# A change to a kernel

A Trainium2 kernel in Tile for eight cores. Each change is traced through the code before it is run; then its result is given, and at the end why.

## The inputs

From the reference program:

~~~python
D_MODEL = 2048
BATCH = 1
SEQ = 512
DEPTH = 1
CHUNK = 64
N_META = 16
SSM_WIDTH = D_MODEL // 2
SSM_GROUP = 16
SSM_GROUPS = SSM_WIDTH // SSM_GROUP
SSM_STATE = 64
SB_WIDTH = D_MODEL // 2
SB_HEADS = 8
SB_HEAD_DIM = SB_WIDTH // SB_HEADS
Q_BLOCK = 128
IN_WIDTH = 2 * SSM_WIDTH + 4 * SB_WIDTH
DEEPNORM_ALPHA = (2.0 * DEPTH) ** 0.25
DEEPNORM_BETA = (8.0 * DEPTH) ** -0.25
LN_EPS = 1e-5
DT_MIN = 1e-3
DT_MAX = 1e-1
kernel_name = "hybrid_s5_stickbreaking_gated_deepnorm"
~~~

The reference program's inputs, by name, type and shape, before any split over the cores:

~~~text
x: bfloat16 [1, 512, 2048]
meta_tokens: bfloat16 [16, 2048]
w_in: bfloat16 [1, 2048, 6144]
ssm_lambda_re: bfloat16 [1, 64, 64]
ssm_lambda_im: bfloat16 [1, 64, 64]
ssm_log_dt: bfloat16 [1, 64]
ssm_b_re: bfloat16 [1, 64, 64, 16]
ssm_b_im: bfloat16 [1, 64, 64, 16]
ssm_c_re: bfloat16 [1, 64, 16, 64]
ssm_c_im: bfloat16 [1, 64, 16, 64]
ssm_d: bfloat16 [1, 64, 16]
w_glu: bfloat16 [1, 1024, 2048]
b_glu: bfloat16 [1, 2048]
w_branch_ssm: bfloat16 [1, 1024, 2048]
w_branch_sb: bfloat16 [1, 1024, 2048]
w_gate: bfloat16 [1, 2048, 4096]
b_gate: bfloat16 [1, 4096]
w_out: bfloat16 [1, 2048, 2048]
ln_gain: bfloat16 [1, 2048]
ln_bias: bfloat16 [1, 2048]
~~~

## The kernel

This version passes the check below. Parts that the changes do not touch are left out, as marked.

~~~python
import math
import concourse.bass as bass
from concourse import mybir
BF = mybir.dt.bfloat16
F32 = mybir.dt.float32
AF = mybir.ActivationFunctionType
OP = mybir.AluOpType
ALL = ("core_a", "core_b", "hbm")
ALPHA = 2.0 ** 0.25
EPS = 1e-5
TWO_PI = 2.0 * math.pi
C1 = 6.28125
C2 = 0.0019350051879882812
C3 = TWO_PI - C1 - C2
MAGIC = 12582912.0
PI_SAFE = 3.1415925
NCH = 65
def input_shard_spec():
    return {
        "x": (None, None, ALL),
        "meta_tokens": (None, ALL),
        "ssm_lambda_re": (None, ALL, None),
# ... lines 23 to 35 left out
def kernel(tc, ins, outs):
# ... lines 37 to 40 left out
    V, S, G, PE, SP = nc.vector, nc.scalar, nc.gpsimd, nc.tensor, nc.sync
    groups = [list(range(8))]
    with (
        tc.sbuf_pool(name="wt", bufs=1) as wt,
        tc.sbuf_pool(name="ac", bufs=1) as ac,
        tc.sbuf_pool(name="tm", bufs=2) as tm,
        tc.psum_pool(name="mm", bufs=4) as mm,
        tc.psum_pool(name="aux", bufs=4) as aux,
    ):
        z_all = ac.tile([128, 8, 512], BF, name="z_all")
        s_all = ac.tile([128, 8, 512], BF, name="s_all")
        o_all = ac.tile([128, 8, 512], BF, name="o_all")
        xT = ac.tile([128, 8, 2, 528], BF, name="xT")
        xpiece = [(c, a, b) for c in range(2) for a, b in ((0, 272), (272, 528))]
        shared = [z_all, s_all, o_all]
        cc_guard = tc.collective(replica_groups=groups, shared_outs=[t[:] for t in [*shared, xT]], sems=len(shared) + 4)
        cc = cc_guard.__enter__()
        if True:
            sem_of = {id(t): s for t, s in zip(shared, cc.sems)}
            def allgather(dst, src):
                s = sem_of[id(dst)]
                inc = cc.remote_dma_broadcast_einops(dst[:], src, remote_sem=s, repeat="R p f -> S p R f")
                cc.wait_inc(s, inc, acquire=[dst[:]])
            pid = nc.partition_id()
            ms = tc.manual_schedule(engines={mybir.EngineType.DVE, mybir.EngineType.Pool, mybir.EngineType.PE, mybir.EngineType.Activation, mybir.EngineType.SP})
            ms.__enter__()
            pp_guard = tc.sbuf_pool(name="pp", bufs=1)
            pp = pp_guard.__enter__()
            ident = ac.tile([128, 128], BF, name="ident")
            G.memset(ident[:], 0.0)
            G.affine_select(
                out=ident[:], in_=ident[:], compare_op=OP.not_equal, fill=1.0, base=0, pattern=[[-1, 128]],
                channel_multiplier=1,
            )
            swp = ac.tile([128, 128], BF, name="swp")
            V.tensor_copy(swp[:, 0:64], ident[:, 64:128])
            V.tensor_copy(swp[:, 64:128], ident[:, 0:64])
            sgn = ac.tile([128, 1], F32, name="sgn")
            V.memset(sgn[0:64], 1.0)
            V.memset(sgn[64:128], -1.0)
            zero = ac.tile([128, 528], BF, name="zero")
            V.memset(zero[:], 0.0)
            blk = ac.tile([128, 8, 16], BF, name="blk")
# ... lines 84 to 92 left out
            emask = [ac.tile([128, 1], F32, name=f"emask{e}") for e in range(2)]
# ... lines 94 to 98 left out
            nio = ac.tile([128, NCH], F32, name="nio")
            G.iota(nio[:], pattern=[[1, NCH]], base=0, channel_multiplier=0, allow_small_or_imprecise_dtypes=True)
            xc = ac.tile([128, 4, 256], BF, name="xc")
            mt_sb = ac.tile([16, 256], BF, name="mt_sb")
            w6 = [(pp if i in (0, 2, 3) else wt).tile([128, 16, 128], BF, name=f"w6_{i}") for i in range(6)]
            def load_w6(i, c):
                SP.dma_start(
                    out=w6[i][:].rearrange("p (r c) n -> p r c n", c=2)[:, :, c, :],
                    in_=w_in[0, :, bass.ds(pid * 128 + i * 1024, 128)].rearrange(
                        "(r c p) n -> p r c n", p=128, c=2
                    )[:, :, c, :],
                )
            xv = x[0].rearrange("(t p) d -> p t d", p=128)
            nat = pp.tile([23, 128], BF, name="nat")
            ldt = ac.tile([128, 8], BF, name="ldt")
            bs1 = pp.tile([128, 8, 16], BF, name="bs1")
            bs2 = pp.tile([128, 8, 16], BF, name="bs2")
            cn1 = pp.tile([128, 128], BF, name="cn1")
            cn2 = pp.tile([128, 128], BF, name="cn2")
            br = ins["ssm_b_re"][0].rearrange("g p c -> p g c")
            bi = ins["ssm_b_im"][0].rearrange("g p c -> p g c")
            cr = ins["ssm_c_re"][0].rearrange("g c p -> (g c) p")
            ci = ins["ssm_c_im"][0].rearrange("g c p -> (g c) p")
            for hf in range(2):
                SP.dma_start(out=xc[:, 2 * hf : 2 * hf + 2, :], in_=xv[:, 2 * hf : 2 * hf + 2, :])
            S.dma_start(out=mt_sb[:], in_=ins["meta_tokens"][:, :])
            S.dma_start(out=nat[0:8, 0:64], in_=ins["ssm_lambda_re"][0])
            S.dma_start(out=nat[8:16, 0:64], in_=ins["ssm_lambda_im"][0])
            S.dma_start(out=ldt[:], in_=ins["ssm_log_dt"][0].partition_broadcast(128))
            S.dma_start(out=nat[22:23, :], in_=ins["ssm_d"].rearrange("o g c -> o (g c)"))
            S.dma_start(
                out=nat[16:18, :],
                in_=ins["b_glu"].rearrange("o (i c) -> (o i) c", i=2)[:, bass.ds(pid * 128, 128)],
            )
            for i in range(2):
                S.dma_start(
                    out=nat[18 + 2 * i : 20 + 2 * i, :],
                    in_=ins["b_gate"][0, bass.ds(pid * 256 + i * 2048, 256)].rearrange("(h p) -> h p", p=128),
                )
# ... lines 138 to 147 left out
            load_w6(2, 0)
            load_w6(3, 0)
            for i in (0, 2, 3):
                load_w6(i, 1)
            load_w6(4, 0)
            load_w6(4, 1)
            load_w6(5, 0)
            load_w6(5, 1)
            load_w6(1, 0)
            load_w6(1, 1)
            wg = wt.tile([128, 16, 2, 256], BF, name="wg")
            for i in range(2):
                for hk in range(2):
                    SP.dma_start(
                        out=wg[:, 8 * hk : 8 * hk + 8, i, :],
                        in_=ins["w_gate"][
                            0, hk * 1024 : hk * 1024 + 1024, bass.ds(pid * 256 + i * 2048, 256)
                        ].rearrange("(k p) c -> p k c", p=128),
                    )
            wl = wt.tile([128, 8, 2, 128], BF, name="wl")
# ... lines 168 to 172 left out
            wbb = wt.tile([128, 8, 256], BF, name="wbb")
            SP.dma_start(out=wbb[:], in_=ins["w_branch_sb"][0].rearrange("(k p) c -> p k c", p=128))
            wbs = wt.tile([128, 8, 256], BF, name="wbs")
            SP.dma_start(out=wbs[:], in_=ins["w_branch_ssm"][0].rearrange("(k p) c -> p k c", p=128))
            wo = wt.tile([128, 16, 256], BF, name="wo")
            SP.dma_start(out=wo[:], in_=ins["w_out"][0].rearrange("(k p) c -> p k c", p=128))
            gain = ac.tile([128, 256], BF, name="gain")
            SP.dma_start(out=gain[:], in_=ins["ln_gain"][0].partition_broadcast(128))
            beta = ac.tile([128, 256], BF, name="beta")
            SP.dma_start(out=beta[:], in_=ins["ln_bias"][0].partition_broadcast(128))
            mine = ac.tile([128, 2, 528], BF, name="mine")
            warm = aux.tile([128, 512], F32, name="aux", tag="aux")
            def warm_up(n):
                for _ in range(n):
                    PE.matmul(warm[:], lhsT=zero[:, 0:128], rhs=zero[:, 0:512], start=True, stop=True)
            warm_up(5)
            for i, (c, a, b) in enumerate(xpiece):
                pxt = aux.tile([128, 528], BF, name="aux", tag="aux")
                if a == 0:
                    PE.transpose(pxt[:, 0:16], mt_sb[:, c * 128 : (c + 1) * 128], ident[0:16, 0:16])
                for t in range(2 * (i % 2), 2 * (i % 2) + 2):
                    PE.transpose(
                        pxt[:, 16 + t * 128 : 144 + t * 128], xc[:, t, c * 128 : (c + 1) * 128], ident[:]
                    )
                V.tensor_copy(mine[:, c, a:b], pxt[:, a:b])
            for i, (c, a, b) in enumerate(xpiece):
                s = cc.sems[len(shared) + i]
                inc = cc.remote_dma_broadcast_einops(
                    xT[:, :, c, a:b], mine[:, c, a:b], remote_sem=s, repeat="R p f -> S p R f"
                )
                cc.wait_inc(s, inc, acquire=[xT[:, :, c, a:b]])
            pu = mm.tile([128, 512], F32, name="mm", tag="mm")
            pq = mm.tile([128, 512], F32, name="mm", tag="mm")
            pk = mm.tile([128, 512], F32, name="mm", tag="mm")
            pm = mm.tile([128, 3, 16], F32, name="mm", tag="mm")
            WT = [ac.tile([128, 8, 128], BF, name=f"WT{e}") for e in range(2)]
            CP = ac.tile([128, 8, 8, 32], BF, name="CP")
            V.memset(CP[:], 0.0)
            MT = ac.tile([128, 8, 128], BF, name="MT")
            COS = ac.tile([128, 8, NCH], F32, name="COS")
            SSIN = ac.tile([128, 8, NCH], F32, name="SSIN")
            RD = ac.tile([128, 8, NCH], F32, name="RD")
            W = pp.tile([128, 8, 128], BF, name="W")
            X1b = pp.tile([128, 128], BF, name="X1b")
            CW = pp.tile([128, 8, 128], BF, name="CW")
            par = ac.tile([128, 23], F32, name="par")
            hbias = ac.tile([128, 5], F32, name="hbias")
            def small(name, n=8):
                return ac.tile([128, n], F32, name=name)
            hpi = ac.tile([128, 1], F32, name="hpi")
            V.memset(hpi[:], math.pi / 2)
            def to_nearest(k, v, scale):
                V.tensor_scalar(k, v, scale, MAGIC, OP.mult, OP.add)
                V.tensor_scalar(k, k, -MAGIC, None, OP.add)
            def prep():
                pt = aux.tile([128, 24], BF, name="aux", tag="aux")
                PE.transpose(pt[:, 0:23], nat[:], ident[0:23, 0:23])
                V.tensor_copy(par[:], pt[:, 0:23])
                LR, LI = par[:, 0:8], par[:, 8:16]
                V.tensor_scalar(hbias[:], par[:, 17:22], 0.5, None, OP.mult)
                DT = small("DT")
                S.activation(DT[:], ldt[:], AF.Exp)
                pc = aux.tile([128, 2, 128], BF, name="aux", tag="aux")
                PE.transpose(pc[:, 0, :], cn1[:], ident[:])
                PE.transpose(pc[:, 1, :], cn2[:], ident[:])
                Y1 = pp.tile([128, 8, 16], F32, name="Y1")
                Y2 = pp.tile([128, 8, 16], F32, name="Y2")
                V.tensor_scalar(Y1[:].rearrange("p g c -> p (g c)"), pc[:, 0, :], sgn[:], None, OP.mult)
                V.tensor_scalar(Y2[:].rearrange("p g c -> p (g c)"), pc[:, 1, :], -1.0, None, OP.mult)
# ... lines 242 to 267 left out
                ra = pp.tile([128, 8, NCH], F32, name="ra")
                ka = pp.tile([128, 8, NCH], F32, name="ka")
# ... lines 270 to 284 left out
                PR = ac.tile([128, 9, 8], F32, name="PR")
                PI = ac.tile([128, 9, 8], F32, name="PI")
# ... lines 287 to 302 left out
                ta = ac.tile([128, 4, 8], F32, name="ta")
                tb = ac.tile([128, 4, 8], F32, name="tb")
# ... lines 305 to 314 left out
                X1 = ac.tile([128, 8, 16], F32, name="X1")
                X2 = pp.tile([128, 8, 16], F32, name="X2")
                xt = pp.tile([128, 8, 16], F32, name="xt")
# ... lines 318 to 326 left out
                wa = pp.tile([128, 8, 8, 16], F32, name="wa")
                wb = pp.tile([128, 8, 8, 16], F32, name="wb")
# ... lines 329 to 340 left out
                ca = pp.tile([128, 8, 9, 16], F32, name="ca")
                cb = pp.tile([128, 8, 9, 16], F32, name="cb")
# ... lines 343 to 354 left out
                for e in range(2):
# ... lines 356 to 361 left out
                yield
                S.activation(SSIN[0:64], ra[0:64], AF.Sin, scale=2.0 * PI_SAFE)
                S.activation(SSIN[64:128], ra[64:128], AF.Sin, scale=-2.0 * PI_SAFE)
                S.activation(COS[:], ka[:], AF.Sin, scale=-TWO_PI, bias=hpi[:])
                yield
            steps = prep()
            next(steps)
            warm_up(6)
            for _ in range(4):
                next(steps)
            for i, (c, a, b) in enumerate(xpiece):
                t0 = 256 * (i % 2)
                for p, wi in ((pu, 0), (pq, 2), (pk, 3)):
                    for r in range(8):
                        PE.matmul(
                            p[:, t0 : t0 + 256], lhsT=w6[wi][:, 2 * r + c, :], rhs=xT[:, r, c, 16 + t0 : 272 + t0],
                            start=(i == 0 and r == 0), stop=(i == 3 and r == 7), skip_group_check=True,
                        )
            def meta(i, wi):
                for k in range(16):
                    PE.matmul(
                        pm[:, i, :], lhsT=w6[wi][:, k, :], rhs=xT[:, k // 2, k % 2, 0:16], start=k == 0, stop=k == 15
                    )
            u_sb = ac.tile([128, 528], BF, name="u_sb")
            q_sb = ac.tile([128, 512], BF, name="q_sb")
            k_sb = ac.tile([128, 528], BF, name="k_sb")
            S.activation(u_sb[:, 16:528], pu[:], AF.Copy)
            meta(0, 0)
            S.activation(u_sb[:, 0:16], pm[:, 0, :], AF.Copy)
            meta(1, 3)
            S.activation(q_sb[:], pq[:], AF.Copy)
            S.activation(k_sb[:, 16:528], pk[:], AF.Copy)
            S.activation(k_sb[:, 0:16], pm[:, 1, :], AF.Copy)
            pp_guard.__exit__(None, None, None)
            lp_guard = tc.sbuf_pool(name="lp", bufs=1, reuse_waits="tile")
            lp = lp_guard.__enter__()
            def proj(wslice):
                p = mm.tile([128, 512], F32, name="mm", tag="mm")
                for k in range(16):
                    PE.matmul(p[:], lhsT=wslice(k), rhs=xT[:, k // 2, k % 2, 16:528], start=k == 0, stop=k == 15)
                return p
            meta(2, 4)
            pv = proj(lambda k: w6[4][:, k, :])
            vT = lp.tile([128, 640], BF, name="vT")
            G.memset(vT[:, 528:640], 0.0)
            S.activation(vT[:, 16:528], pv[:], AF.Copy, scale=2.0)
            S.activation(vT[:, 0:16], pm[:, 2, :], AF.Copy, scale=2.0)
            for hf in range(2):
                pw = aux.tile([128, 4, 128], BF, name="aux", tag="aux")
# ... lines 411 to 414 left out
            for hf in range(2):
                pr = aux.tile([128, 4, 128], F32, name="aux", tag="aux")
# ... lines 417 to 424 left out
            V.scalar_tensor_tensor(MT[:, 0, :], ident[:], par[:, 22:23], MT[:, 0, :], OP.mult, OP.add)
            uv = u_sb[:].rearrange("p (n j) -> p n j", j=8)
            Sb = ac.tile([128, 8, NCH], BF, name="Sb")
            g0 = ac.tile([128, 8, NCH], F32, name="g0")
            g1 = ac.tile([128, 8, NCH], F32, name="g1")
            for q in range(4):
                s_ = aux.tile([128, 2, NCH], F32, name="aux", tag="aux")
# ... lines 432 to 439 left out
            py = mm.tile([128, 64, 8], F32, name="mm", tag="mm")
# ... lines 441 to 445 left out
            for hf in range(2):
                sw = aux.tile([128, 4, NCH], F32, name="aux", tag="aux")
# ... lines 448 to 454 left out
            Pt = ac.tile([128, 8, 64], BF, name="Pt")
            Qt = ac.tile([128, 8, 64], BF, name="Qt")
            V.tensor_tensor(Qt[:], g1[:, :, 1:NCH], SSIN[:, :, 1:NCH], OP.mult)
            V.tensor_tensor(Pt[:], g1[:, :, 1:NCH], COS[:, :, 1:NCH], OP.mult)
            tts = []
            att = lp.tile([128, 1344], F32, name="att")
            a0 = 0
            for i in range(4):
                K = 144 + 128 * i
# ... lines 464 to 466 left out
                for c0 in range(0, K, 264):
# ... lines 468 to 470 left out
                    pz = aux.tile([128, 512], F32, name="aux", tag="aux")
# ... lines 472 to 480 left out
            pg = proj(lambda k: w6[5][:, k, :])
            tg2 = lp.tile([128, 512], F32, name="tg2", tag="tga")
            S.activation(tg2[:], pg[:], AF.Tanh, scale=0.5)
            ph = aux.tile([128, 8, 64], F32, name="aux", tag="aux")
            PE.matmul(ph[:], lhsT=swp[:], rhs=Qt[:], start=True, stop=False)
            PE.matmul(ph[:], lhsT=ident[:], rhs=Pt[:], start=False, stop=True)
            Hb = ac.tile([128, 8, 64], BF, name="Hb")
            S.activation(Hb[:], ph[:], AF.Copy)
            v_sb = lp.tile([128, 5, 128], BF, name="v_sb")
            pvt = aux.tile([128, 5, 128], BF, name="aux", tag="aux")
            for b in range(5):
                PE.transpose(pvt[:, b, :], vT[:, b * 128 : (b + 1) * 128], ident[:])
            S.activation(v_sb[:], pvt[:], AF.Copy)
            sgb = lp.tile([128, 512], F32, name="sgb", tag="tgb")
            V.scalar_tensor_tensor(sgb[:], tg2[:], 1.0, pg[:], OP.add, OP.mult)
            pg1 = proj(lambda k: w6[1][:, k, :])
            tg1 = lp.tile([128, 512], F32, name="tg1", tag="tga")
            S.activation(tg1[:], pg1[:], AF.Tanh, scale=0.5)
            for j in range(8):
                for g in range(8):
                    q = g // 2
                    PE.matmul(
                        py[32 * q : 32 * q + 32, :, j], lhsT=CP[:, g, j, :], rhs=Hb[:, g, :], start=False,
                        stop=(g % 2 == 1), skip_group_check=True, tile_position=(0, 32 * q),
                    )
            z_sb = ac.tile([128, 512], BF, name="z_sb")
            S.activation(z_sb[:], py[:].rearrange("p n j -> p (n j)"), AF.Gelu_apprx_tanh)
            allgather(z_all, z_sb[:])
            sgs = lp.tile([128, 512], F32, name="sgs")
            V.scalar_tensor_tensor(sgs[:], tg1[:], 1.0, pg1[:], OP.add, OP.mult)
            gt = [[None, None], [None, None]]
            def gate(i, h):
                p = proj(lambda k: wg[:, k, i, h * 128 : (h + 1) * 128])
                g_ = lp.tile([128, 512], F32, name=f"gt{i}{h}")
                S.activation(g_[:], p[:], AF.Tanh, scale=0.5, bias=hbias[:, 1 + 2 * i + h : 2 + 2 * i + h])
                gt[i][h] = g_
            po = mm.tile([128, 512], F32, name="mm", tag="mm")
            ats = []
            for i in range(4):
                K = 144 + 128 * i
# ... lines 521 to 523 left out
                it = tm.tile([128, 529], F32, name="att_i")
# ... lines 525 to 529 left out
                at = lp.tile([128, nb * 128], BF, name=f"att_a{i}")
# ... lines 531 to 533 left out
            gate(0, 0)
            for i in range(4):
                nb = i + 2
                at = ats[i]
                pat = aux.tile([128, 5, 128], BF, name="aux", tag="aux")
                for b in range(nb):
                    PE.transpose(pat[:, b, :], at[:, b * 128 : (b + 1) * 128], ident[:])
                aT = tm.tile([128, 5, 128], BF, name="att_aT")
                S.activation(aT[:, 0:nb, :], pat[:, 0:nb, :], AF.Copy)
                if i == 1:
                    gate(0, 1)
                for b in range(nb):
                    PE.matmul(
                        po[:, i * 128 : (i + 1) * 128], lhsT=v_sb[:, b, :], rhs=aT[:, b, :], start=b == 0,
                        stop=b == nb - 1,
                    )
            ob = lp.tile([128, 512], BF, name="ob")
            V.tensor_tensor(ob[:], po[:], sgb[:], OP.mult)
            allgather(o_all, ob[:])
            pb = mm.tile([128, 512], F32, name="mm", tag="mm")
            for r in range(8):
                PE.matmul(pb[:], lhsT=wl[:, r, 1, :], rhs=z_all[:, r, :], start=r == 0, stop=r == 7)
            tB = lp.tile([128, 512], F32, name="tB", tag="tga")
            S.activation(tB[:], pb[:], AF.Tanh, scale=0.5, bias=hbias[:, 0:1])
            V.scalar_tensor_tensor(tB[:], tB[:], 1.0, sgs[:], OP.add, OP.mult)
            pa = mm.tile([128, 512], F32, name="mm", tag="mm")
            for r in range(8):
                PE.matmul(pa[:], lhsT=wl[:, r, 0, :], rhs=z_all[:, r, :], start=r == 0, stop=r == 7)
            s_sb = lp.tile([128, 512], BF, name="s_sb")
            V.scalar_tensor_tensor(s_sb[:], pa[:], par[:, 16:17], tB[:], OP.add, OP.mult)
            allgather(s_all, s_sb[:])
            gate(1, 0)
            gate(1, 1)
            m2 = [lp.tile([128, 512], F32, name=f"m2_{h}") for h in range(2)]
            def branch_sb(c0, c1):
                for h in range(2):
                    p = mm.tile([128, 512], F32, name="mm", tag="mm")
                    for r in range(8):
                        PE.matmul(
                            p[:, 0 : c1 - c0], lhsT=wbb[:, r, h * 128 : (h + 1) * 128], rhs=o_all[:, r, c0:c1],
                            start=r == 0, stop=r == 7,
                        )
                    V.scalar_tensor_tensor(
                        m2[h][:, c0:c1], gt[1][h][:, c0:c1], 1.0, p[:, 0 : c1 - c0], OP.add, OP.mult
                    )
            pieces = [(0, 256), (256, 384), (384, 512)]
            mx = [lp.tile([128, 2, c1 - c0], BF, name=f"mx{c0}") for c0, c1 in pieces]
            m_all = [lp.tile([128, 8, 2, c1 - c0], BF, name=f"m_all{c0}") for c0, c1 in pieces]
            st_all = [lp.tile([128, 8, 6], F32, name=f"st_all{i}") for i in range(4)]
            f_all = [lp.tile([128, 8, 256], BF, name=f"f_all{i}") for i in range(4)]
            shared2 = [*m_all, *st_all, *f_all]
            cc_guard.__exit__(None, None, None)
            with tc.collective(replica_groups=groups, shared_outs=[t[:] for t in shared2], sems=len(shared2)) as cc:
                sem_of.update({id(t): s for t, s in zip(shared2, cc.sems)})
                def branch_ssm(i):
                    c0, c1 = pieces[i]
                    n = c1 - c0
                    for h in range(2):
                        p = mm.tile([128, 512], F32, name="mm", tag="mm")
# ... lines 593 to 597 left out
                        t_ = tm.tile([128, 256], F32, name="m1")
# ... lines 599 to 604 left out
                    )
                    cc.wait_inc(s, inc, acquire=[m_all[i][:]])
                branch_sb(0, 256)
                branch_ssm(0)
# ... lines 609 to 611 left out
                epst = lp.tile([128, 1], F32, name="epst")
                V.memset(epst[:], EPS / (ALPHA * ALPHA))
                hh = att[:, 0:1024].rearrange("p (t c) -> p t c", t=4)
                fin = lp.tile([128, 4, 256], BF, name="fin")
                def finish(t):
                    mv = tm.tile([128, 2], F32, name="mv")
                    V.bn_aggr(mv[:], st_all[t][:].rearrange("p r s -> p (r s)"))
                    rs = tm.tile([128, 1], F32, name="rs")
                    S.activation(rs[:], mv[:, 1:2], AF.Sqrt, bias=epst[:])
                    n_ = tm.tile([128, 256], F32, name="nrm")
# ... lines 622 to 628 left out
                for t in range(4):
                    i = next(j for j, (c0, c1) in enumerate(pieces) if c0 <= 128 * t < c1)
                    o0 = 128 * t - pieces[i][0]
                    p = mm.tile([128, 512], F32, name="mm", tag="mm")
# ... lines 633 to 639 left out
                    bst = tm.tile([128, 6], F32, name="bst")
# ... lines 641 to 648 left out
~~~

## The check

Each version is built for the chip and then run in the instruction-level simulator with its race detector on. The run must end, and the outputs must be finite and agree with the reference within bounds. A version can fail by a data race, a semaphore race, a deadlock, NaN or inf, wrong values, a read of memory that it has not written, or a refusal by the build. The simulator fills memory that was never written with NaN and refuses most reads of bytes that still belong to an earlier tile. Tile gives a tile its slot at its first write; tiles of one tag take their slots in the order in which the code first writes them, while other ready work may be reordered; a deadlock over slots is found when the kernel is built.

## Change 1, to the kernel above

~~~diff
--- before.py
+++ after.py
@@ -44,8 +44,9 @@
         tc.sbuf_pool(name="wt", bufs=1) as wt,
         tc.sbuf_pool(name="ac", bufs=1) as ac,
         tc.sbuf_pool(name="tm", bufs=2) as tm,
-        tc.psum_pool(name="mm", bufs=4) as mm,
-        tc.psum_pool(name="aux", bufs=4) as aux,
+        tc.psum_pool(name="mm", bufs=3) as mm,
+        tc.psum_pool(name="aux", bufs=3) as aux,
+        tc.psum_pool(name="px", bufs=1) as px,
     ):
         z_all = ac.tile([128, 8, 512], BF, name="z_all")
         s_all = ac.tile([128, 8, 512], BF, name="s_all")
@@ -66,6 +67,8 @@
             ms.__enter__()
             pp_guard = tc.sbuf_pool(name="pp", bufs=1)
             pp = pp_guard.__enter__()
+            zero = ac.tile([128, 528], BF, name="zero")
+            V.memset(zero[:], 0.0)
             ident = ac.tile([128, 128], BF, name="ident")
             G.memset(ident[:], 0.0)
             G.affine_select(
@@ -78,8 +81,6 @@
             sgn = ac.tile([128, 1], F32, name="sgn")
             V.memset(sgn[0:64], 1.0)
             V.memset(sgn[64:128], -1.0)
-            zero = ac.tile([128, 528], BF, name="zero")
-            V.memset(zero[:], 0.0)
             blk = ac.tile([128, 8, 16], BF, name="blk")
             G.memset(blk[:], 1.0)
             G.affine_select(
@@ -109,7 +110,8 @@
                     )[:, :, c, :],
                 )
             xv = x[0].rearrange("(t p) d -> p t d", p=128)
-            nat = pp.tile([23, 128], BF, name="nat")
+            nat = pp.tile([17, 128], BF, name="nat")
+            natb = pp.tile([6, 128], BF, name="natb")
             ldt = ac.tile([128, 8], BF, name="ldt")
             bs1 = pp.tile([128, 8, 16], BF, name="bs1")
             bs2 = pp.tile([128, 8, 16], BF, name="bs2")
@@ -119,22 +121,21 @@
             bi = ins["ssm_b_im"][0].rearrange("g p c -> p g c")
             cr = ins["ssm_c_re"][0].rearrange("g c p -> (g c) p")
             ci = ins["ssm_c_im"][0].rearrange("g c p -> (g c) p")
-            for hf in range(2):
-                SP.dma_start(out=xc[:, 2 * hf : 2 * hf + 2, :], in_=xv[:, 2 * hf : 2 * hf + 2, :])
+            wg = wt.tile([128, 16, 2, 256], BF, name="wg")
+            def load_wg(i, c):
+                SP.dma_start(
+                    out=wg[:].rearrange("p (r c) i n -> p r c i n", c=2)[:, :, c, i, :],
+                    in_=ins["w_gate"][0, :, bass.ds(pid * 256 + i * 2048, 256)].rearrange(
+                        "(r c p) n -> p r c n", p=128, c=2
+                    )[:, :, c, :],
+                )
+            S.dma_start(out=xc[:, 0:2, :], in_=xv[:, 0:2, :])
             S.dma_start(out=mt_sb[:], in_=ins["meta_tokens"][:, :])
+            S.dma_start(out=xc[:, 2:4, :], in_=xv[:, 2:4, :])
             S.dma_start(out=nat[0:8, 0:64], in_=ins["ssm_lambda_re"][0])
             S.dma_start(out=nat[8:16, 0:64], in_=ins["ssm_lambda_im"][0])
             S.dma_start(out=ldt[:], in_=ins["ssm_log_dt"][0].partition_broadcast(128))
-            S.dma_start(out=nat[22:23, :], in_=ins["ssm_d"].rearrange("o g c -> o (g c)"))
-            S.dma_start(
-                out=nat[16:18, :],
-                in_=ins["b_glu"].rearrange("o (i c) -> (o i) c", i=2)[:, bass.ds(pid * 128, 128)],
-            )
-            for i in range(2):
-                S.dma_start(
-                    out=nat[18 + 2 * i : 20 + 2 * i, :],
-                    in_=ins["b_gate"][0, bass.ds(pid * 256 + i * 2048, 256)].rearrange("(h p) -> h p", p=128),
-                )
+            S.dma_start(out=nat[16:17, :], in_=ins["ssm_d"].rearrange("o g c -> o (g c)"))
             V.tensor_copy(nat[0:16, 64:128], nat[0:16, 0:64])
             load_w6(0, 0)
             SP.dma_start(out=cn1[:, 0:64], in_=cr)
@@ -145,31 +146,29 @@
             SP.dma_start(out=bs1[64:128], in_=bi)
             SP.dma_start(out=bs2[0:64], in_=bi)
             SP.dma_start(out=bs2[64:128], in_=br)
-            load_w6(2, 0)
-            load_w6(3, 0)
-            for i in (0, 2, 3):
+            load_wg(0, 0)
+            load_w6(0, 1)
+            SP.dma_start(
+                out=natb[0:2, :],
+                in_=ins["b_glu"].rearrange("o (i c) -> (o i) c", i=2)[:, bass.ds(pid * 128, 128)],
+            )
+            for i in range(2):
+                SP.dma_start(
+                    out=natb[2 + 2 * i : 4 + 2 * i, :],
+                    in_=ins["b_gate"][0, bass.ds(pid * 256 + i * 2048, 256)].rearrange("(h p) -> h p", p=128),
+                )
+            load_wg(0, 1)
+            for i in (2, 3, 4, 5, 1):
+                load_w6(i, 0)
                 load_w6(i, 1)
-            load_w6(4, 0)
-            load_w6(4, 1)
-            load_w6(5, 0)
-            load_w6(5, 1)
-            load_w6(1, 0)
-            load_w6(1, 1)
-            wg = wt.tile([128, 16, 2, 256], BF, name="wg")
-            for i in range(2):
-                for hk in range(2):
-                    SP.dma_start(
-                        out=wg[:, 8 * hk : 8 * hk + 8, i, :],
-                        in_=ins["w_gate"][
-                            0, hk * 1024 : hk * 1024 + 1024, bass.ds(pid * 256 + i * 2048, 256)
-                        ].rearrange("(k p) c -> p k c", p=128),
-                    )
             wl = wt.tile([128, 8, 2, 128], BF, name="wl")
             for i in range(2):
                 SP.dma_start(
                     out=wl[:, :, i, :],
                     in_=ins["w_glu"][0, :, bass.ds(pid * 128 + i * 1024, 128)].rearrange("(k p) c -> p k c", p=128),
                 )
+            load_wg(1, 0)
+            load_wg(1, 1)
             wbb = wt.tile([128, 8, 256], BF, name="wbb")
             SP.dma_start(out=wbb[:], in_=ins["w_branch_sb"][0].rearrange("(k p) c -> p k c", p=128))
             wbs = wt.tile([128, 8, 256], BF, name="wbs")
@@ -202,9 +201,7 @@
                 )
                 cc.wait_inc(s, inc, acquire=[xT[:, :, c, a:b]])
             pu = mm.tile([128, 512], F32, name="mm", tag="mm")
-            pq = mm.tile([128, 512], F32, name="mm", tag="mm")
-            pk = mm.tile([128, 512], F32, name="mm", tag="mm")
-            pm = mm.tile([128, 3, 16], F32, name="mm", tag="mm")
+            pm = px.tile([128, 3, 16], F32, name="pm")
             WT = [ac.tile([128, 8, 128], BF, name=f"WT{e}") for e in range(2)]
             CP = ac.tile([128, 8, 8, 32], BF, name="CP")
             V.memset(CP[:], 0.0)
@@ -215,10 +212,13 @@
             W = pp.tile([128, 8, 128], BF, name="W")
             X1b = pp.tile([128, 128], BF, name="X1b")
             CW = pp.tile([128, 8, 128], BF, name="CW")
-            par = ac.tile([128, 23], F32, name="par")
+            par = ac.tile([128, 17], F32, name="par")
+            bia = ac.tile([128, 6], F32, name="bia")
             hbias = ac.tile([128, 5], F32, name="hbias")
             def small(name, n=8):
                 return ac.tile([128, n], F32, name=name)
+            ra = pp.tile([128, 8, NCH], F32, name="ra")
+            ka = pp.tile([128, 8, NCH], F32, name="ka")
             hpi = ac.tile([128, 1], F32, name="hpi")
             V.memset(hpi[:], math.pi / 2)
             def to_nearest(k, v, scale):
@@ -226,19 +226,11 @@
                 V.tensor_scalar(k, k, -MAGIC, None, OP.add)
             def prep():
                 pt = aux.tile([128, 24], BF, name="aux", tag="aux")
-                PE.transpose(pt[:, 0:23], nat[:], ident[0:23, 0:23])
-                V.tensor_copy(par[:], pt[:, 0:23])
+                PE.transpose(pt[:, 0:17], nat[:], ident[0:17, 0:17])
+                V.tensor_copy(par[:], pt[:, 0:17])
                 LR, LI = par[:, 0:8], par[:, 8:16]
-                V.tensor_scalar(hbias[:], par[:, 17:22], 0.5, None, OP.mult)
                 DT = small("DT")
                 S.activation(DT[:], ldt[:], AF.Exp)
-                pc = aux.tile([128, 2, 128], BF, name="aux", tag="aux")
-                PE.transpose(pc[:, 0, :], cn1[:], ident[:])
-                PE.transpose(pc[:, 1, :], cn2[:], ident[:])
-                Y1 = pp.tile([128, 8, 16], F32, name="Y1")
-                Y2 = pp.tile([128, 8, 16], F32, name="Y2")
-                V.tensor_scalar(Y1[:].rearrange("p g c -> p (g c)"), pc[:, 0, :], sgn[:], None, OP.mult)
-                V.tensor_scalar(Y2[:].rearrange("p g c -> p (g c)"), pc[:, 1, :], -1.0, None, OP.mult)
                 yield
                 xl = small("xl")
                 V.tensor_tensor(xl[:], LR, DT[:], OP.mult)
@@ -265,8 +257,6 @@
                 k8 = small("k8")
                 to_nearest(k8[:], rth[:], 8.0 / TWO_PI)
                 V.scalar_tensor_tensor(p8[:], rth[:], 8.0 / TWO_PI, k8[:], OP.mult, OP.subtract)
-                ra = pp.tile([128, 8, NCH], F32, name="ra")
-                ka = pp.tile([128, 8, NCH], F32, name="ka")
                 V.tensor_tensor(
                     ra[:], p8[:].unsqueeze(2).to_broadcast([128, 8, NCH]),
                     nio[:].unsqueeze(1).to_broadcast([128, 8, NCH]), OP.mult,
@@ -338,6 +328,14 @@
                 )
                 V.tensor_copy(RD[:], r8[:].unsqueeze(2).to_broadcast([128, 8, NCH]))
                 V.memset(RD[:, :, 0:1], 0.0)
+                yield
+                pc = aux.tile([128, 2, 128], BF, name="aux", tag="aux")
+                PE.transpose(pc[:, 0, :], cn1[:], ident[:])
+                PE.transpose(pc[:, 1, :], cn2[:], ident[:])
+                Y1 = pp.tile([128, 8, 16], F32, name="Y1")
+                Y2 = pp.tile([128, 8, 16], F32, name="Y2")
+                V.tensor_scalar(Y1[:].rearrange("p g c -> p (g c)"), pc[:, 0, :], sgn[:], None, OP.mult)
+                V.tensor_scalar(Y2[:].rearrange("p g c -> p (g c)"), pc[:, 1, :], -1.0, None, OP.mult)
                 ca = pp.tile([128, 8, 9, 16], F32, name="ca")
                 cb = pp.tile([128, 8, 9, 16], F32, name="cb")
                 sh9 = [128, 8, 9, 16]
@@ -352,6 +350,7 @@
                 V.tensor_tensor(
                     CW[:].rearrange("p g (k c) -> p g k c", c=16), ca[:, :, 0:8, :], cb[:, :, 0:8, :], OP.add
                 )
+                yield
                 for e in range(2):
                     G.tensor_tensor(
                         CP[:].rearrange("p (q e) j m -> p q e j m", e=2)[:, :, e, :, 16 * e : 16 * e + 16],
@@ -359,24 +358,37 @@
                         cb[:].rearrange("p (q e) k c -> p q e k c", e=2)[:, :, e, 1:9, :],
                         OP.add,
                     )
-                yield
-                S.activation(SSIN[0:64], ra[0:64], AF.Sin, scale=2.0 * PI_SAFE)
-                S.activation(SSIN[64:128], ra[64:128], AF.Sin, scale=-2.0 * PI_SAFE)
-                S.activation(COS[:], ka[:], AF.Sin, scale=-TWO_PI, bias=hpi[:])
-                yield
-            steps = prep()
-            next(steps)
-            warm_up(6)
-            for _ in range(4):
-                next(steps)
-            for i, (c, a, b) in enumerate(xpiece):
-                t0 = 256 * (i % 2)
-                for p, wi in ((pu, 0), (pq, 2), (pk, 3)):
-                    for r in range(8):
-                        PE.matmul(
-                            p[:, t0 : t0 + 256], lhsT=w6[wi][:, 2 * r + c, :], rhs=xT[:, r, c, 16 + t0 : 272 + t0],
-                            start=(i == 0 and r == 0), stop=(i == 3 and r == 7), skip_group_check=True,
-                        )
+            def own_piece(i, evac):
+                c, a, b = xpiece[i]
+                pxt = aux.tile([128, 528], BF, name="aux", tag="aux")
+                if a == 0:
+                    PE.transpose(pxt[:, 0:16], mt_sb[:, c * 128 : (c + 1) * 128], ident[0:16, 0:16])
+                for t in range(2 * (i % 2), 2 * (i % 2) + 2):
+                    PE.transpose(
+                        pxt[:, 16 + t * 128 : 144 + t * 128], xc[:, t, c * 128 : (c + 1) * 128], ident[:]
+                    )
+                if evac is V:
+                    V.tensor_copy(mine[:, c, a:b], pxt[:, a:b])
+                else:
+                    S.activation(mine[:, c, a:b], pxt[:, a:b], AF.Copy)
+                s = cc.sems[len(shared) + i]
+                inc = cc.remote_dma_broadcast_einops(
+                    xT[:, :, c, a:b], mine[:, c, a:b], remote_sem=s, repeat="R p f -> S p R f"
+                )
+                cc.wait_inc(s, inc, acquire=[xT[:, :, c, a:b]])
+            def partial(p, wslice, c, h):
+                t0, n = (0, 512) if h is None else (256 * h, 256)
+                for r in range(8):
+                    PE.matmul(
+                        p[:, t0 : t0 + n], lhsT=wslice(2 * r + c), rhs=xT[:, r, c, 16 + t0 : 16 + t0 + n],
+                        start=(c == 0 and not h and r == 0), stop=(c == 1 and h != 0 and r == 7),
+                        skip_group_check=True,
+                    )
+            def proj(wslice):
+                p = mm.tile([128, 512], F32, name="mm", tag="mm")
+                partial(p, wslice, 0, None)
+                partial(p, wslice, 1, None)
+                return p
             def meta(i, wi):
                 for k in range(16):
                     PE.matmul(
@@ -385,27 +397,43 @@
             u_sb = ac.tile([128, 528], BF, name="u_sb")
             q_sb = ac.tile([128, 512], BF, name="q_sb")
             k_sb = ac.tile([128, 528], BF, name="k_sb")
+            gt = [[ac.tile([128, 512], F32, name=f"gt0{h}") for h in range(2)], [None, None]]
+            def wu(k):
+                return w6[0][:, k, :]
+            def wgate(i, h):
+                return lambda k: wg[:, k, i, h * 128 : (h + 1) * 128]
+            warm_up(5)
+            own_piece(0, V)
+            own_piece(1, V)
+            steps = prep()
+            next(steps)
+            warm_up(4)
+            for _ in range(3):
+                next(steps)
+            partial(pu, wu, 0, 0)
+            partial(pu, wu, 0, 1)
+            own_piece(2, S)
+            own_piece(3, S)
+            next(steps)
+            ptb = aux.tile([128, 24], BF, name="aux", tag="aux")
+            PE.transpose(ptb[:, 0:6], natb[:], ident[0:6, 0:6])
+            S.activation(bia[:], ptb[:, 0:6], AF.Copy)
+            S.activation(hbias[:], ptb[:, 1:6], AF.Copy, scale=0.5)
+            S.activation(SSIN[0:64], ra[0:64], AF.Sin, scale=2.0 * PI_SAFE)
+            S.activation(SSIN[64:128], ra[64:128], AF.Sin, scale=-2.0 * PI_SAFE)
+            S.activation(COS[:], ka[:], AF.Sin, scale=-TWO_PI, bias=hpi[:])
+            pg0 = [mm.tile([128, 512], F32, name="mm", tag="mm") for h in range(2)]
+            for h in range(2):
+                partial(pg0[h], wgate(0, h), 0, None)
+            partial(pu, wu, 1, 0)
+            partial(pu, wu, 1, 1)
+            meta(0, 0)
             S.activation(u_sb[:, 16:528], pu[:], AF.Copy)
-            meta(0, 0)
             S.activation(u_sb[:, 0:16], pm[:, 0, :], AF.Copy)
-            meta(1, 3)
-            S.activation(q_sb[:], pq[:], AF.Copy)
-            S.activation(k_sb[:, 16:528], pk[:], AF.Copy)
-            S.activation(k_sb[:, 0:16], pm[:, 1, :], AF.Copy)
-            pp_guard.__exit__(None, None, None)
-            lp_guard = tc.sbuf_pool(name="lp", bufs=1, reuse_waits="tile")
-            lp = lp_guard.__enter__()
-            def proj(wslice):
-                p = mm.tile([128, 512], F32, name="mm", tag="mm")
-                for k in range(16):
-                    PE.matmul(p[:], lhsT=wslice(k), rhs=xT[:, k // 2, k % 2, 16:528], start=k == 0, stop=k == 15)
-                return p
-            meta(2, 4)
-            pv = proj(lambda k: w6[4][:, k, :])
-            vT = lp.tile([128, 640], BF, name="vT")
-            G.memset(vT[:, 528:640], 0.0)
-            S.activation(vT[:, 16:528], pv[:], AF.Copy, scale=2.0)
-            S.activation(vT[:, 0:16], pm[:, 2, :], AF.Copy, scale=2.0)
+            next(steps, None)
+            for h in range(2):
+                partial(pg0[h], wgate(0, h), 1, None)
+                S.activation(gt[0][h][:], pg0[h][:], AF.Tanh, scale=0.5, bias=hbias[:, 1 + h : 2 + h])
             for hf in range(2):
                 pw = aux.tile([128, 4, 128], BF, name="aux", tag="aux")
                 for j in range(4):
@@ -422,7 +450,7 @@
                     blk[:, 4 * hf : 4 * hf + 4, :].unsqueeze(1).to_broadcast([128, 8, 4, 16]),
                     OP.mult,
                 )
-            V.scalar_tensor_tensor(MT[:, 0, :], ident[:], par[:, 22:23], MT[:, 0, :], OP.mult, OP.add)
+            V.scalar_tensor_tensor(MT[:, 0, :], ident[:], par[:, 16:17], MT[:, 0, :], OP.mult, OP.add)
             uv = u_sb[:].rearrange("p (n j) -> p n j", j=8)
             Sb = ac.tile([128, 8, NCH], BF, name="Sb")
             g0 = ac.tile([128, 8, NCH], F32, name="g0")
@@ -437,7 +465,7 @@
                         )
                 S.activation(Sb[:, 2 * q : 2 * q + 2, :], s_[:], AF.Copy)
                 V.tensor_tensor(g0[:, 2 * q : 2 * q + 2, :], s_[:], COS[:, 2 * q : 2 * q + 2, :], OP.mult)
-            py = mm.tile([128, 64, 8], F32, name="mm", tag="mm")
+            py = px.tile([128, 64, 8], F32, name="py", tag="py")
             for d in range(8):
                 PE.matmul(
                     py[:, :, d:8], lhsT=MT[:, d, :], rhs=uv[:, 2:66, 0 : 8 - d], start=d == 0, stop=False,
@@ -456,6 +484,36 @@
             Qt = ac.tile([128, 8, 64], BF, name="Qt")
             V.tensor_tensor(Qt[:], g1[:, :, 1:NCH], SSIN[:, :, 1:NCH], OP.mult)
             V.tensor_tensor(Pt[:], g1[:, :, 1:NCH], COS[:, :, 1:NCH], OP.mult)
+            pq = proj(lambda k: w6[2][:, k, :])
+            S.activation(q_sb[:], pq[:], AF.Copy)
+            ph = aux.tile([128, 8, 64], F32, name="aux", tag="aux")
+            PE.matmul(ph[:], lhsT=swp[:], rhs=Qt[:], start=True, stop=False)
+            PE.matmul(ph[:], lhsT=ident[:], rhs=Pt[:], start=False, stop=True)
+            Hb = ac.tile([128, 8, 64], BF, name="Hb")
+            S.activation(Hb[:], ph[:], AF.Copy)
+            pk = proj(lambda k: w6[3][:, k, :])
+            meta(1, 3)
+            S.activation(k_sb[:, 16:528], pk[:], AF.Copy)
+            S.activation(k_sb[:, 0:16], pm[:, 1, :], AF.Copy)
+            for j in range(8):
+                for g in range(8):
+                    q = g // 2
+                    PE.matmul(
+                        py[32 * q : 32 * q + 32, :, j], lhsT=CP[:, g, j, :], rhs=Hb[:, g, :], start=False,
+                        stop=(g % 2 == 1), skip_group_check=True, tile_position=(0, 32 * q),
+                    )
+            z_sb = ac.tile([128, 512], BF, name="z_sb")
+            S.activation(z_sb[:], py[:].rearrange("p n j -> p (n j)"), AF.Gelu_apprx_tanh)
+            allgather(z_all, z_sb[:])
+            pp_guard.__exit__(None, None, None)
+            lp_guard = tc.sbuf_pool(name="lp", bufs=1, reuse_waits="tile")
+            lp = lp_guard.__enter__()
+            pv = proj(lambda k: w6[4][:, k, :])
+            meta(2, 4)
+            vT = lp.tile([128, 640], BF, name="vT")
+            V.memset(vT[:, 528:640], 0.0)
+            S.activation(vT[:, 16:528], pv[:], AF.Copy, scale=2.0)
+            S.activation(vT[:, 0:16], pm[:, 2, :], AF.Copy, scale=2.0)
             tts = []
             att = lp.tile([128, 1344], F32, name="att")
             a0 = 0
@@ -478,43 +536,6 @@
                     out=tt[:, K - 128 : K], in_=tt[:, K - 128 : K], compare_op=OP.is_gt, fill=-1.0, base=0,
                     pattern=[[-1, 128]], channel_multiplier=1,
                 )
-            pg = proj(lambda k: w6[5][:, k, :])
-            tg2 = lp.tile([128, 512], F32, name="tg2", tag="tga")
-            S.activation(tg2[:], pg[:], AF.Tanh, scale=0.5)
-            ph = aux.tile([128, 8, 64], F32, name="aux", tag="aux")
-            PE.matmul(ph[:], lhsT=swp[:], rhs=Qt[:], start=True, stop=False)
-            PE.matmul(ph[:], lhsT=ident[:], rhs=Pt[:], start=False, stop=True)
-            Hb = ac.tile([128, 8, 64], BF, name="Hb")
-            S.activation(Hb[:], ph[:], AF.Copy)
-            v_sb = lp.tile([128, 5, 128], BF, name="v_sb")
-            pvt = aux.tile([128, 5, 128], BF, name="aux", tag="aux")
-            for b in range(5):
-                PE.transpose(pvt[:, b, :], vT[:, b * 128 : (b + 1) * 128], ident[:])
-            S.activation(v_sb[:], pvt[:], AF.Copy)
-            sgb = lp.tile([128, 512], F32, name="sgb", tag="tgb")
-            V.scalar_tensor_tensor(sgb[:], tg2[:], 1.0, pg[:], OP.add, OP.mult)
-            pg1 = proj(lambda k: w6[1][:, k, :])
-            tg1 = lp.tile([128, 512], F32, name="tg1", tag="tga")
-            S.activation(tg1[:], pg1[:], AF.Tanh, scale=0.5)
-            for j in range(8):
-                for g in range(8):
-                    q = g // 2
-                    PE.matmul(
-                        py[32 * q : 32 * q + 32, :, j], lhsT=CP[:, g, j, :], rhs=Hb[:, g, :], start=False,
-                        stop=(g % 2 == 1), skip_group_check=True, tile_position=(0, 32 * q),
-                    )
-            z_sb = ac.tile([128, 512], BF, name="z_sb")
-            S.activation(z_sb[:], py[:].rearrange("p n j -> p (n j)"), AF.Gelu_apprx_tanh)
-            allgather(z_all, z_sb[:])
-            sgs = lp.tile([128, 512], F32, name="sgs")
-            V.scalar_tensor_tensor(sgs[:], tg1[:], 1.0, pg1[:], OP.add, OP.mult)
-            gt = [[None, None], [None, None]]
-            def gate(i, h):
-                p = proj(lambda k: wg[:, k, i, h * 128 : (h + 1) * 128])
-                g_ = lp.tile([128, 512], F32, name=f"gt{i}{h}")
-                S.activation(g_[:], p[:], AF.Tanh, scale=0.5, bias=hbias[:, 1 + 2 * i + h : 2 + 2 * i + h])
-                gt[i][h] = g_
-            po = mm.tile([128, 512], F32, name="mm", tag="mm")
             ats = []
             for i in range(4):
                 K = 144 + 128 * i
@@ -531,25 +552,26 @@
                 ats.append(at)
                 G.memset(at[:, K : nb * 128], 0.0)
                 V.tensor_tensor(at[:, 0:K], it[:, 1 : K + 1], it[:, 0:K], OP.subtract)
-            gate(0, 0)
-            for i in range(4):
-                nb = i + 2
-                at = ats[i]
-                pat = aux.tile([128, 5, 128], BF, name="aux", tag="aux")
-                for b in range(nb):
-                    PE.transpose(pat[:, b, :], at[:, b * 128 : (b + 1) * 128], ident[:])
-                aT = tm.tile([128, 5, 128], BF, name="att_aT")
-                S.activation(aT[:, 0:nb, :], pat[:, 0:nb, :], AF.Copy)
-                if i == 1:
-                    gate(0, 1)
-                for b in range(nb):
-                    PE.matmul(
-                        po[:, i * 128 : (i + 1) * 128], lhsT=v_sb[:, b, :], rhs=aT[:, b, :], start=b == 0,
-                        stop=b == nb - 1,
-                    )
-            ob = lp.tile([128, 512], BF, name="ob")
-            V.tensor_tensor(ob[:], po[:], sgb[:], OP.mult)
-            allgather(o_all, ob[:])
+            v_sb = lp.tile([128, 5, 128], BF, name="v_sb")
+            pvt = aux.tile([128, 5, 128], BF, name="aux", tag="aux")
+            for b in range(5):
+                PE.transpose(pvt[:, b, :], vT[:, b * 128 : (b + 1) * 128], ident[:])
+            S.activation(v_sb[:], pvt[:], AF.Copy)
+            pg = proj(lambda k: w6[5][:, k, :])
+            tg2 = lp.tile([128, 512], F32, name="tg2", tag="tga")
+            S.activation(tg2[:], pg[:], AF.Tanh, scale=0.5)
+            sgb = lp.tile([128, 512], F32, name="sgb", tag="tgb")
+            V.scalar_tensor_tensor(sgb[:], tg2[:], 1.0, pg[:], OP.add, OP.mult)
+            pg1 = proj(lambda k: w6[1][:, k, :])
+            tg1 = lp.tile([128, 512], F32, name="tg1", tag="tga")
+            S.activation(tg1[:], pg1[:], AF.Tanh, scale=0.5)
+            sgs = lp.tile([128, 512], F32, name="sgs")
+            V.scalar_tensor_tensor(sgs[:], tg1[:], 1.0, pg1[:], OP.add, OP.mult)
+            def gate(i, h):
+                p = proj(wgate(i, h))
+                g_ = lp.tile([128, 512], F32, name=f"gt{i}{h}")
+                S.activation(g_[:], p[:], AF.Tanh, scale=0.5, bias=hbias[:, 1 + 2 * i + h : 2 + 2 * i + h])
+                gt[i][h] = g_
             pb = mm.tile([128, 512], F32, name="mm", tag="mm")
             for r in range(8):
                 PE.matmul(pb[:], lhsT=wl[:, r, 1, :], rhs=z_all[:, r, :], start=r == 0, stop=r == 7)
@@ -560,9 +582,27 @@
             for r in range(8):
                 PE.matmul(pa[:], lhsT=wl[:, r, 0, :], rhs=z_all[:, r, :], start=r == 0, stop=r == 7)
             s_sb = lp.tile([128, 512], BF, name="s_sb")
-            V.scalar_tensor_tensor(s_sb[:], pa[:], par[:, 16:17], tB[:], OP.add, OP.mult)
+            V.scalar_tensor_tensor(s_sb[:], pa[:], bia[:, 0:1], tB[:], OP.add, OP.mult)
             allgather(s_all, s_sb[:])
-            gate(1, 0)
+            po = px.tile([128, 64, 8], F32, name="po", tag="py")[:].rearrange("p n j -> p (n j)")
+            for i in range(4):
+                nb = i + 2
+                at = ats[i]
+                pat = aux.tile([128, 5, 128], BF, name="aux", tag="aux")
+                for b in range(nb):
+                    PE.transpose(pat[:, b, :], at[:, b * 128 : (b + 1) * 128], ident[:])
+                aT = tm.tile([128, 5, 128], BF, name="att_aT")
+                S.activation(aT[:, 0:nb, :], pat[:, 0:nb, :], AF.Copy)
+                if i == 1:
+                    gate(1, 0)
+                for b in range(nb):
+                    PE.matmul(
+                        po[:, i * 128 : (i + 1) * 128], lhsT=v_sb[:, b, :], rhs=aT[:, b, :], start=b == 0,
+                        stop=b == nb - 1,
+                    )
+            ob = lp.tile([128, 512], BF, name="ob")
+            V.tensor_tensor(ob[:], po, sgb[:], OP.mult)
+            allgather(o_all, ob[:])
             gate(1, 1)
             m2 = [lp.tile([128, 512], F32, name=f"m2_{h}") for h in range(2)]
             def branch_sb(c0, c1):
~~~

### Trace

1. The hunks, in order.
 - PSUM: `mm` 4→3, `aux` 4→3, new pool `px` with one buffer per tag.
 - `zero` and its memset move ahead of `ident`.
 - `nat` shrinks to 17 rows; `natb` [6,128] takes the biases; `wg` and `load_wg` move up; loads are reordered, `xc` moves to the S queue.
 - `pq`, `pk` leave the first `mm` group; `pm` goes to `px`.
 - `par` becomes 17 wide, `bia` [128,6] is new; `ra`, `ka` are created earlier.
 - `prep`: C transposes move later, yields move, the Sin activations of `SSIN` and `COS` leave it.
 - New `own_piece`, `partial`, `proj`; a new main sequence replaces the old projections; `gt[0]` moves to `ac`.
 - `py` in `px`, tag "py"; q and k come later, Hb, Gelu and the z gather earlier; `pp` closes later.
 - `v_sb`, the gates, `pg`, `pg1` are reordered; `po` shares tag "py"; `bia[:, 0:1]` replaces `par[:, 16:17]`.

2. PSUM space. `mm` 3 + `aux` 3 + `px` tags "pm" and "py" 2 = 8 banks. `py` and `po` are 64·8·4 = 2048 bytes, one bank; `pxt` is 1056 bytes. It fits exactly.

3. Can `po` wait for ever on `py`? The last reader of `py` is the Gelu into `z_sb`, ahead of `po` in the code and dependent only on earlier matmuls. The slot comes free. In `mm`, `pu`, `pg0[0]`, `pg0[1]` fill three slots; `pq` needs the evacuation of `pu` into `u_sb`, written before it. Later projections are each evacuated before three more are needed.

4. `aux` with three slots: `warm` is held through `warm_up(4)`, so the `pxt` tiles and `pt` pass through the other two slots, each freed by its V copy. Nothing ahead of `warm_up(4)` needs three other tiles live at once. No cycle is visible.

5. Accumulation flags in `partial`. For `pu`: c=0,h=0,r=0 gives start True; c=0,h=1 gives `not h` False, so the second half finds bits cleared by the first start and overwrites, which the Trainium skill's PSUM page describes for disjoint columns of one bank. A middle trip, c=1,h=0,r=3, adds. Stop falls on c=1,h=1,r=7. For h=None, start is c=0,r=0 and stop c=1,r=7, since `None != 0`. The groups `pg0[0]` and `pg0[1]` are in different banks. Sound.

6. Parameter columns. `nat` row 16 is ssm_d, so `par[:, 16:17]` in `MT` is right. `natb` rows 0..1 are b_glu and 2..5 b_gate; `bia[:, 0:1]` is old column 16, and `ptb[:, 1:6]` times 0.5 is old 17..21. The odd 17-element transpose zeroes a neighbouring half-word, column 17 of a 24-wide tile, unread. All three DMAs fill `natb` before its transpose.

7. Generator steps. The passing code made five `next` calls, the fifth running the Sin lines to the closing yield, so it had five yields: the one after DT, two in left-out lines, two around Sin. The new one removes the last two and adds two. The calls are 1 + 3 + 1, then `next(steps, None)`, which runs the CP additions to the end. `ra` and `ka` are complete before the Sin lines if the two unseen yields precede the C work; part of `prep` is left out.

8. Pool lifetime. `w6[0]`, `w6[2]`, `w6[3]` live in `pp`; their last uses are `partial(pu, ...)` and `meta(0, 0)`, `pq`, `pk` and `meta(1, 3)`, all before the moved `pp_guard.__exit__`. `w6[4]`, `w6[5]`, `w6[1]` are in `wt`. The two 2 KiB gate tiles in `ac` are a small growth. No fault.

9. Is the work that `own_piece` now does removed from its old place? The hunk at old 145,31 ends at old line 175, `wbs = ...`; the next begins at old line 202, the `)` ahead of `cc.wait_inc(s, inc, acquire=[xT[:, :, c, a:b]])`. Both have offset −1 there. Old lines 176 to 201 are therefore untouched: `warm_up(5)`, the loop `for i, (c, a, b) in enumerate(xpiece):` with the four `pxt` transposes and `V.tensor_copy(mine...)`, and the second loop with `s = cc.sems[len(shared) + i]` and its broadcast. They still run.

10. The whole exchange is thus done twice. Indices: first loop i=0 uses `cc.sems[3]`, i=3 uses `cc.sems[6]`; then `own_piece(0, V)` uses `cc.sems[3]` again, and `own_piece(3, S)` `cc.sems[6]` again. Each sends `mine` into the same `xT[:, :, c, a:b]` of all eight cores. In the passing code each of the seven semaphores serves one broadcast and one wait.

11. Can increments of the second round meet the first round's wait? On receiver B the first wait on `cc.sems[3]` expects one share from each of eight senders. Sender A's second broadcast of piece 0 depends on A's own state: its rewrite of `mine` after its first send, and at most its own first acquire of that `xT` slice. Neither says that B has received core C's first share. A's second increment can arrive at B in place of C's first, and B's wait reaches its count with C's bytes missing. The DMA page of the Trainium skill warns of this arithmetic: two DMAs in flight on one semaphore let a later one fill the earlier count.

12. Does something between the rounds close it? In the printed lines the two rounds are separated by local work: memsets, tile creation, `warm_up(5)`, two transposes, a copy. No cross-core barrier or acknowledgement is printed between them; the `tc.collective` that both use is entered before both. So the hole stays open.

13. Data under it: the bytes sent are equal in both rounds. Reads of `xT` with c=0 start after `own_piece(1, V)`, with c=1 after `own_piece(3, S)`. Values would agree if the final counts are cumulative. A second remote write beside a first write is a further possible race, but a sender's reuse of `mine` probably orders its own two sends.

14. Weighing. Banks, slots, flags, parameter columns, yields and lifetimes close. What remains is the surviving old exchange, putting two rounds of increments on each of `cc.sems[3]` to `cc.sems[6]` with no ordering against the receivers' first waits. This is structural, so the race detector is expected to report it as a semaphore race; a data race on `xT` ranks second.

Verdict before the run: it fails with a semaphore race (chance of passing: 10 in 100).

### Result

The version failed with a data race.

~~~text
concourse.bass_interp.WorkerRaceCondition: Worker process crashed during simulation: 1 (exit code 1), 2 (exit code 1), 4 (exit code 1), 5 (exit code 1), 6 (exit code 1), 7 (exit code 1), 8 (exit code 1)
Worker 1 raised bass_rust.RaceCondition: Multi-core race on xT_115: prior op issued by core 2, current op issued by core 2 (detected on core 0)
WRITE(xT_115) without proper synchronization with prior op WRITE(xT_115) that updates collective_3_88 to 6, but this WRITE only waited on collective_3_88 >= 0.
Prior Instruction I-243 :  PL RemoteDMABroadcastHostgenTriggerAnt wait:S[monotonic_255]>=R[Pool_monotonic_255_cnt] out=[dt.bfloat16@xT_115_set:[[8448, 128], [1056, 8], [1, 272]]] in=[dt.bfloat16@mine_218_set:[[1056, 128], [1, 272]]] contiguous_bytes=544 remote_sem=104 remote_sem_name=collective_3_88 local_sem_update=SyncUpdate(sync_type='semaphore', id=125, ant_name='DMAHOSTGEN1_88', update_mode='sem-add-imm', update_value=16, update_reg=None) src_stride_d=0 src_stride_i=262144 src_stride_j=0 dst_stride_s=2112 dst_stride_i=262144 dst_stride_j=0 dim_i=128 dim_j=1 dst_shared=False cce=0 cce_dtyp [cut]
Current Instruction I-286 :  PL RemoteDMABroadcastHostgenTriggerAnt wait:S[DVE_88]>=15 out=[dt.bfloat16@xT_115_set:[[8448, 128], [1056, 8], [1, 272]]] in=[dt.bfloat16@mine_218_set:[[1056, 128], [1, 272]]] contiguous_bytes=544 remote_sem=104 remote_sem_name=collective_3_88 local_sem_update=SyncUpdate(sync_type='semaphore', id=125, ant_name='DMAHOSTGEN1_88', update_mode='sem-add-imm', update_value=16, update_reg=None) src_stride_d=0 src_stride_i=262144 src_stride_j=0 dst_stride_s=2112 dst_stride_i=262144 dst_stride_j=0 dim_i=128 dim_j=1 dst_shared=False cce=0 cce_dtype=0 replica_group_size=8 por [cut]
Prior Instruction Traceback:
File "kernel.py", line 199, in kernel
inc = cc.remote_dma_broadcast_einops(
~~~

## Trying a fix

Steps 9 and 10 name it. I-243, traced to line 199, is the old loop's broadcast; I-286 sends the same 272-column `mine` slice to the same `xT_115` bytes and `collective_3_88`, having waited there for 0. Its traceback is not printed; `own_piece(0, V)` likely issues it. Only `own_piece` should send.

~~~diff
--- before.py
+++ after.py
@@ -185,20 +185,4 @@
                 for _ in range(n):
                     PE.matmul(warm[:], lhsT=zero[:, 0:128], rhs=zero[:, 0:512], start=True, stop=True)
-            warm_up(5)
-            for i, (c, a, b) in enumerate(xpiece):
-                pxt = aux.tile([128, 528], BF, name="aux", tag="aux")
-                if a == 0:
-                    PE.transpose(pxt[:, 0:16], mt_sb[:, c * 128 : (c + 1) * 128], ident[0:16, 0:16])
-                for t in range(2 * (i % 2), 2 * (i % 2) + 2):
-                    PE.transpose(
-                        pxt[:, 16 + t * 128 : 144 + t * 128], xc[:, t, c * 128 : (c + 1) * 128], ident[:]
-                    )
-                V.tensor_copy(mine[:, c, a:b], pxt[:, a:b])
-            for i, (c, a, b) in enumerate(xpiece):
-                s = cc.sems[len(shared) + i]
-                inc = cc.remote_dma_broadcast_einops(
-                    xT[:, :, c, a:b], mine[:, c, a:b], remote_sem=s, repeat="R p f -> S p R f"
-                )
-                cc.wait_inc(s, inc, acquire=[xT[:, :, c, a:b]])
             pu = mm.tile([128, 512], F32, name="mm", tag="mm")
             pm = px.tile([128, 3, 16], F32, name="pm")
~~~

Each piece is then transposed, copied and sent once, so each of `cc.sems[3]` to `cc.sems[6]` carries one round of 16 and no second write meets `xT`. `warm` is first written by the later `warm_up(5)`, leaving two `aux` slots for the pieces. The PSUM total stays at eight banks. The remaining risk is a fault hidden so far: the unprinted yields of `prep`, or `po` sharing the slot of `py`. All trace clean, so passing is likely. Chance of passing: 86 in 100.

The patched version passed the check.

The run confirms the cause: with the old round gone, no race or other fault shows. The patched version was not run on a chip. The patch cures the fault by removing the duplicate remote writes, and keeps the order that the change introduced. It gives up the earlier of two `warm_up(5)` calls, whose removal no run tested alone.

## Why change 1 failed

The deciding rule, from the message, is that remote writes by two different instructions to the same bytes need an ordering, and a local wait on the sender's copy into `mine` supplies none. Before the change, each piece of `xT` had one send per core, so no such pair existed.

Both rounds carry the same bytes, and readers need the counts of both. On a chip the result would be the same, and only the checker objects.

The trace in hindsight. Steps 9 and 10 found the leftover exchange, and its lines alone showed the fault. Step 13 then dismissed the pair that the message reports: "a sender's reuse of `mine` probably orders its own two sends". At most that orders the first send's read of `mine` before the rewrite. It says nothing of that send's write landing in another core's `xT`.

`cc.wait_inc` announces a count, and later accesses of the acquired buffer wait for it. The first `xT` reads, `partial(pu, wu, 0, 0)`, follow both announcements for their piece and need 32, so no early arrival can release them. The DMA page's shared-semaphore warning concerns a wait that passes on a partial total, which these reads of `xT` do not have. Step 14 ranked the semaphore race first, but the message reports the data race on `xT`.

Two counts are also off, without effect: the old loop of step 9 makes ten transposes into four `pxt` tiles, and `own_piece(0, V)` in step 12 makes three, not two.

To carry over. When an edit moves a broadcast into a helper, check that the old call is gone. If two sends name the same remote destination, look for an ordering of the remote writes themselves; a wait on the sender's source buffer is not one.
